# A change to a kernel

A Trainium2 kernel in raw Bass. Each change is traced through the code before it is run; then its result is given, and at the end why.

## The inputs

From the reference program:

~~~python
D_MODEL = 1024
BATCH = 1
SEQ = 256
DEPTH = 2
CHUNK = 64
N_A_LAYERS = DEPTH // 2
N_B_LAYERS = DEPTH - N_A_LAYERS
EPS = 1e-6
MA_HEADS = 8
MA_QK = 64
MA_V = D_MODEL // MA_HEADS
MA_CONV = 4
MA_QK_COLS = 2 * MA_HEADS * MA_QK
MA_PROJ = MA_QK_COLS + 2 * D_MODEL + 2 * MA_HEADS
SB_HEADS = 16
SB_DIM = D_MODEL // SB_HEADS
SB_BLOCK = 128
PEER_HEADS = 8
PEER_NKEYS = 128
PEER_EXPERTS = PEER_NKEYS * PEER_NKEYS
PEER_QDIM = 256
PEER_TOPK = 16
PEER_BLOCK = 128
PLE_DIM = 256
N_MIXERS = 2
D_FF = 2816
FFN_HALF = 0.5
MLA_HEADS = 16
MLA_Q_RANK = 512
MLA_KV_RANK = 256
MLA_NOPE = 64
MLA_ROPE = 32
MLA_V = 64
ROPE_THETA = 10000.0
FOX_HEADS = 16
FOX_HEAD_DIM = 64
Q_BLOCK = 128
N_MLA_LAYERS = (DEPTH + N_MIXERS - 1) // N_MIXERS
N_FOX_LAYERS = DEPTH // N_MIXERS
_drawn_inputs = setup_inputs
def setup_inputs(seed=0):
    out = dict(first_inputs(seed))
    for name, value in second_inputs(seed + 1).items():
        if name != "x":
            out[name + "_2"] = value
    return out
def setup_inputs(seed=0):
    import zlib
    import numpy as np
    out = dict(_drawn_inputs(seed))
    spreads = {}
    factors = {'ada_b': 3.315,
     'norm_mix_g': 6.409,
     'norm_ffn_g': 4.495,
     'ma_hnorm_g': 7.991,
     'kv_ada_b': 8.0,
     'kv_norm_g': 8.0,
     'k_norm_g': 8.0,
     'sb_q_norm_g': 8.0,
     'mla_g_q_lat_2': 3.612,
     'mla_g_qn_2': 3.76,
     'mla_g_kn_2': 3.477,
     'fox_g_qn_2': 3.949,
     'fox_g_kn_2': 3.056,
     'g_ple_2': 5.648}
    for name, (base, spread) in spreads.items():
        noise = np.random.default_rng([zlib.crc32(name.encode()), seed]).standard_normal(out[name].shape)
        drawn = base * np.exp(spread * noise) if base else spread * noise
        out[name] = __import__('jax').numpy.asarray(drawn.astype(out[name].dtype))
    for name, factor in factors.items():
        out[name] = (out[name] * factor).astype(out[name].dtype)
    return out
~~~

## The kernel

This version passes the check below. Parts that the changes do not touch are left out, as marked.

~~~python
import math
from contextlib import ExitStack
import numpy as np
import concourse.bass as bass
from concourse import mybir
F32 = mybir.dt.float32
F32R = mybir.dt.float32r
I32 = mybir.dt.int32
U32 = mybir.dt.uint32
ALU = mybir.AluOpType
ACT = mybir.ActivationFunctionType
AX = mybir.AxisListType
P = 128
S = 256
NT = S // P
D = 1024
KD = D // P
TW = 512
EPS = 1e-6
HUGE = 3.0e38
MASKED = 1.0e30
MH, MQK, MV = 8, 64, 128
SH, SD = 16, 64
PH, PK, PTOP = 8, 128, 16
PSLOTS = PH * PTOP
FF = 2816
FB = FF // P
AH = 16
MLA_Q, MLA_KV, NOPE, ROPE, AV = 512, 256, 64, 32, 64
MLA_D = NOPE + ROPE
FOX_D = 64
HG = 4
RING = 6
UNIT = 2 * TW
# ... lines 35 to 41 stand in the diff
    ctx = ExitStack()
    with ctx:
        def sb(name, shape, dt=F32):
            return ctx.enter_context(nc.sbuf_tensor("sb_" + name, shape, dt))
        def sem(name):
            return ctx.enter_context(nc.semaphore(name))
        X = sb("x", [P, NT, D])
        H = sb("h", [P, NT, D])
        xt_at = nc.sbuf_base
        XT = (sb("xT_hi", [P, KD, S], F32R), sb("xT_lo", [P, KD, S], F32R))
        XTF = nc.alloc_sbuf_tensor_at("sb_xT_whole", [P, 2 * KD * S], F32, offset=xt_at)
        MOD = sb("mod", [P, 6 * D])
        GAIN = sb("gain", [P, 2, D])
        w_at = nc.sbuf_base
        W = sb("w", [P, RING, UNIT])
# ... lines 57 to 61 left out
        KVMOD = sb("kvmod", [P, 2 * D])
# ... lines 63 to 67 left out
        after = sb("after", [P, P])
# ... lines 69 to 96 left out
        def part(start, *shape, of=None):
            n = int(np.prod(shape))
            assert start + n <= ARENA, (start, shape)
            v = (A if of is None else of)[:, start:start + n]
            if len(shape) == 2:
                v = v.rearrange("p (a b) -> p a b", b=shape[1])
            elif len(shape) == 3:
                v = v.rearrange("p (a b c) -> p a b c", b=shape[1], c=shape[2])
            elif len(shape) == 4:
                v = v.rearrange("p (a b c e) -> p a b c e", b=shape[1], c=shape[2], e=shape[3])
            return v
# ... lines 108 to 110 left out
        def modulation(c):
            if c < 24:
                at_ = c % 12 * TW
                return MOD[:, at_:at_ + TW], c % 12 in (2, 3, 8, 9)
            return KVMOD[:, (c - 24) * TW:(c - 23) * TW], c >= 26
# ... lines 116 to 127 left out
        def linear(name, kc, tiles, width, out, fetch=None, root=None, soft=False, x=XT, of=None):
            stage("linear", weights=name, kc=kc, tiles=tiles, width=width, out=out, fetch=fetch, root=root, soft=soft,
# ... lines 130 to 141 left out
        def model_prep(gain, soft=True, row=False):
            prep((lambda t: X[:, t, :], KD, gain, 0, 0), soft=soft, row=row)
        def model_norm(gain, shift=None, scale=None, ada=()):
            norm(lambda t: X[:, t, :], D, gain, shift, scale, ada=ada)
        def mod(i):
            return MOD[:, i * D:(i + 1) * D]
        def copy_to(dst, width=TW):
            return lambda t, j: ("copy", dst[:, t, j * width:(j + 1) * width])
        def residual(gate):
            return lambda t, j: ("residual", X[:, t, j * TW:(j + 1) * TW],
                                 None if gate is None else gate[:, j * TW:(j + 1) * TW])
        def ffn(name, gain, soft=True):
            model_prep(gain, soft=soft, row=True)
            stage("ffn", weights=name, soft=True)
# ... lines 156 to 158 left out
        m_o = part(6160, NT, D)
        m_h = part(8208, NT, D)
        stage("linearT", weights="ma_w_qk", tiles=2, dst=m_qk, soft=True)
        linear("ma_w_vo", KD, 4, TW, lambda t, j: ("copy by ACT", m_v[:, t, 4 * j:4 * j + 4, 0:MV]) if j < 2
               else ("sigmoid", m_o[:, t, (j - 2) * TW:(j - 1) * TW]))
        stage("gates", weights="ma_w_g", groups=2, m=MH, ada=(6, 7, 8))
# ... lines 165 to 170 left out
        stage("linearT", weights="peer_w_q0", tiles=4, dst=(part(0, 16, S, of=AR), part(4096, 16, S, of=AR)), soft=True)
        stage("subkeys", weights="sub_keys0", soft=True)
# ... lines 173 to 177 left out
        gains.append(("norm_ffn_g1", D))
        def embed(i):
            model_prep(f"g_ple{i}")
            e_g, e_p = part(0, NT, D), part(2048, NT, 256)
# ... lines 182 to 184 left out
            linear(f"ple_proj{i}", 2, 2, TW,
                   lambda t, j: ("residual", X[:, t, j * TW:(j + 1) * TW], e_g[:, t, j * TW:(j + 1) * TW]),
# ... lines 187 to 193 left out
        a_kn = MOD[:, 0:2 * D].rearrange("p (t n) -> p t n", t=NT)
        a_v = MOD[:, 2 * D:4 * D].rearrange("p (t n) -> p t n", t=NT)
# ... lines 196 to 200 left out
        stage("attend", qT=a_qT, kT=a_kT, dk=MLA_D, begun=1, soft=True,
              probs=[part(3 * TW * g, 3 * TW) for g in range(4)], probT=[KVMOD[:, 0:3 * TW], part(6144, 3 * TW)],
# ... lines 203 to 207 left out
        model_prep("g_mix_1", row=True)
        f_k = part(0, NT, D)
        f_q = part(2048, NT, AH, FOX_D + 1)
        f_v = part(4128, NT, D)
        f_qT, f_kT = part(6176, AH, S), part(10272, AH, S)
        stage("fox_in", soft=True, sources=[("fox_w_in", n) for n in range(8, 16)] + [("fox_w_in", n) for n in range(4)] +
              [("fox_w_g", 0)] + [("fox_w_in", n) for n in (*range(4, 8), *range(16, 24))])
        stage("attend", qT=f_qT, kT=f_kT, dk=FOX_D + 1, begun=2, soft=True,
              probs=[part(x, 3 * TW) for x in (0, 1536, 14368, 15904)], probT=[KVMOD[:, 0:3 * TW], MOD[:, D:D + 3 * TW]],
              v=lambda s, h: f_v[:, s, h * AV:(h + 1) * AV])
        linear("fox_w_o", KD, 2, TW, residual(None), soft=True)
        ffn("ffn2_1", "g_ffn2_1")
        embed(1)
        stage_done = sem("stage_done")
# ... lines 222 to 227 stand in the diff
        decay_moved = sem("decay_moved")
        stored = sem("stored")
        w_loaded = [sem(f"w_loaded{q}") for q in range(RING)]
        unit_used = sem("unit_used")
        hi_ready = sem("hi_ready")
        lo_ready = sem("lo_ready")
        names = ["bank_ready", "bank_free0", "bank_free1", "rms_ready", "h_ready", "sq_ready", "sum_ready", "scaled_ready",
                 "turned", "turned_taken0", "turned_taken1",
                 "gates_in", "log_in", "log_out", "scan_ready", "rowsT_ready", "rows_taken", "floor_ready",
                 "decay_spread", "exponent_ready", "exp_ready", "scores_ready", "scores_taken", "probs_ready", "pv_ready",
                 "pv_taken", "max_ready", "probsT_ready",
                 "probsT_taken0", "probsT_taken1", "conv_ready",
                 "hidden_gate", "hidden_silu", "hidden_raw",
                 "x_added", "chunk_turned", "chunk_hi", "chunk_lo", "root_ready", "rs_ready", "diag_ready", "rs_spread",
                 "row_ready", "gains_turned", "gates_scaled", "hidden_hi", "hidden_ready",
                 "cond_ready", "angles_ready", "sines_ready", "key_roots", "keys_ready", "roped", "decay_ready", "h_in_psum", "top_shifted", "top_exp", "picked",
# ... lines 244 to 250 left out
        SEM = {n: sem(n) for n in names}
        row_loaded = [sem(f"row_loaded{q}") for q in range(ROWS)]
# ... lines 253 to 319 left out
        for st in STAGES:
# ... lines 321 to 332 left out
        for st, after_ in zip(STAGES, STAGES[1:] + [{}]):
# ... lines 334 to 336 left out
        for n, st in enumerate(STAGES):
# ... lines 338 to 362 left out
        for st in STAGES[1:]:
            groups.append(groups[-1] + (not st.get("soft")))
        def at(st, name, n=0):
# ... lines 366 to 368 left out
        def loaded(r):
            return row_loaded[r % ROWS], 16 * (r // ROWS + 1)
# ... lines 371 to 410 left out
                        best=more(heads, PTOP), best_at=more(heads * PTOP).bitcast(U32),
                        row=more(heads * PTOP).bitcast(U32), col=more(heads * PTOP).bitcast(U32),
                        rowf=more(heads * PTOP), colf=more(heads * PTOP),
                        exp_row=more(heads * PTOP), exp_col=more(heads * PTOP), sums=more(heads))
        SCORE = part(12288, 16, PK)
        LATE_SCORE = PS[:, 4:8, :].rearrange("p a b -> p (a b)")
        PICK_FIRST = picking(0, SCORE, part(0, PH, PTOP * PTOP), part(4096, PH, PTOP, PTOP), A[:, 10240:12288])
        PICK_SECOND = picking(1, LATE_SCORE.rearrange("p (b c) -> p b c", c=PK),
                              LATE_SCORE.rearrange("p (b c) -> p b c", c=PTOP * PTOP),
                              LATE_SCORE.rearrange("p (h a b) -> p h a b", a=PTOP, b=PTOP), WHF[:, 2048:4096])
        def pick_half(t, half):
            both = PS[:, 5:7, :].rearrange("p a b -> p (a b)")
            return picking(t, w_score, both.rearrange("p (b c) -> p b c", c=PTOP * PTOP),
                           both.rearrange("p (h a b) -> p h a b", a=PTOP, b=PTOP), WHF[:, 4096:5120],
# ... lines 425 to 431 stand in the diff
        WEIGHTS = part(16896, NT, PSLOTS)
        EXPERTF = part(17152, NT, PSLOTS)
        LISTED = part(17408, NT, PSLOTS).bitcast(I32)
        w_kT = XTF[:, 0:2048].rearrange("p (a b) -> p a b", b=S)
        w_v = XTF[:, 2048:4096].rearrange("p (a b) -> p a b", b=D)
        w_xT = WHF[:, 0:1024].rearrange("p (a b) -> p a b", b=P)
        w_xqT = WHF[:, 4096:5120].rearrange("p (a b) -> p a b", b=P)
        w_k, w_q = WHF[:, 1024:2048], WHF[:, 2048:3072]
        w_k2, w_q2 = WHF[:, 3072:4096], WHF[:, 4096:5120]
        w_qT = WHF[:, 3072:4096].rearrange("p (a b) -> p a b", b=P)
        w_log, w_lost = WHF[:, 0:1024], WHF[:, 1024:2048]
        w_att = [WHF[:, 2048:3072], WHF[:, 4096:5120]]
        w_query = WHF[:, 1024:2048].rearrange("p (a b) -> p a b", b=TW)
        w_queryT = WHF[:, 2048:4096].rearrange("p (a b) -> p a b", b=P)
# ... lines 446 to 471 left out
        f_l, f_e, f_c = (MOD[0:16, n * S:(n + 1) * S] for n in range(3))
# ... lines 473 to 487 left out
        r_ang = small[:, 64:128]
        r_turn = small[:, 128:192]
        r_cs = small[:, 192:256]
# ... lines 491 to 493 left out
        q_squares = [x[:, 0:AH * MLA_D] for x in (KVMOD, MOD[:, 4 * D:6 * D])]
# ... lines 495 to 500 left out
        rope_loaded = sem("rope_loaded")
        gains_loaded = sem("gains_loaded")
# ... lines 503 to 505 left out
        def split_hi(act, st, q, turn=0):
# ... lines 507 to 514 left out
        def upper_part(act, st, q, turn=0):
# ... lines 516 to 519 left out
        def split_lo(dve, st, q, turn=0):
# ... lines 521 to 523 left out
        def lower_part(eng, e, st, q, turn=0):
# ... lines 525 to 530 left out
        def _(sp):
            def load(st, n, pos, turn):
                sp.wait_ge(unit_used, turn * RING + pos + 1)
                src = d[st["weights"]][n] if isinstance(n, int) else \
                    d[st["weights"]][bass.ds(n, 1)].rearrange("a p n -> (a p) n")
                sp.dma_start(W[:, pos % RING, 0:st["floats"]], src).then_inc(w_loaded[pos % RING], 16)
            for st in STAGES:
                units, pos = st["units"], st["unit0"]
                turns = units // RING if units >= 2 * RING and not st.get("sources") else 0
                if turns:
                    with sp.Fori(0, turns) as i:
                        for q in range(RING):
                            load(st, i * RING + q, pos + q, i)
                for q in range(turns * RING, units):
                    if st.get("sources"):
                        name, n = st["sources"][q]
                        sp.wait_ge(unit_used, pos + q + 1)
                        sp.dma_start(W[:, (pos + q) % RING, 0:st["floats"]], d[name][n]
                                     ).then_inc(w_loaded[(pos + q) % RING], 16)
                    else:
                        load(st, q, pos + q, 0)
                for n, (name, idx, floats) in enumerate(st.get("loads", ())):
                    sp.wait_ge(unit_used, pos + n + 1)
                    sp.dma_start(W[:, (pos + n) % RING, 0:floats], d[name][idx]
                                 ).then_inc(w_loaded[(pos + n) % RING], 16)
                for n, c in enumerate(st.get("ada", ())):
# ... lines 557 to 563 stand in the diff
                                     d["ada_w0"][4 * c + u] if c < 12 else d["ada_w1"][4 * (c - 12) + u]
                                     ).then_inc(w_loaded[pos % RING], 16)
            sp.wait_ge(stage_done, 4 * (groups[-1] + 1))
            sp.dma_start(d["out"], X[:, :, :]).then_inc(stored, 16)
            sp.wait_ge(stored, 16)
        @block.gpsimd
        def _(pool):
            pool.memset(ident[:, :], 0.0)
            pool.memset(ones[:, :], 1.0)
            pool.memset(never[:, :], 0.0)
            pool.memset(causal[:, :], 0.0)
            pool.memset(zrow[:, :].bitcast(F32), 0.0)
            pool.memset(warm[:, :].bitcast(F32), 1.0)
            pool.memset(groups_sum[:, :], 0.0)
            pool.memset(eps[:, :], EPS)
# ... lines 579 to 600 left out
            pool.drain().then_inc(consts_ready, 1)
            pool.memset(own_column[:, :, :], 0.0)
            pool.drain()
            pool.affine_select(out=own_column[:, :, :], in_=own_column[:, :, :], compare_op=ALU.not_equal, fill=1.0,
                               base=0, pattern=[[1, 32], [-1, 32]], channel_multiplier=0)
            pool.drain().then_inc(consts_ready, 1)
            def weave(st):
                def claim(name, count):
                    pool.wait_ge(SEM[name], count)
                    pool.sem_inc(SEM["claimed"], 1)
                for r in range(8 * PSLOTS):
                    w, n = r // PSLOTS, r % PSLOTS
                    layer, t, kind = window(w)
                    if kind == 0 and w and n in ((0,) if w == 2 else (0, PSLOTS // 2)):
                        claim("picked", at(st, "picked", {2: 1, 4: 2, 6: 4}[w] + (n > 0)))
                    if kind and n == 0:
                        claim("listed", w // 2 + 1)
# ... lines 618 to 625 stand in the diff
                pool.wait_ge(SEM["key_roots"], at(st, "key_roots", 1))
                for t in range(NT):
                    root = rs[:, t * AH:(t + 1) * AH].unsqueeze(2)
                    for lo, hi, x in source(t):
                        ins = pool.tensor_tensor(k(t)[:, :, lo:hi], x, root.to_broadcast([P, AH, hi - lo]), ALU.mult)
                ins.then_inc(SEM["keys_ready"], 1)
            def mla_in(st):
                keys_scaled(st, lambda t: a_k[:, t, :, :], lambda t: (
                    (0, NOPE, a_kn[:, t, :].rearrange("p (h e) -> p h e", e=NOPE)),
                    (NOPE, MLA_D, r_pe[:, t, :].unsqueeze(1).to_broadcast([P, AH, ROPE]))))
            def fox_in(st):
                k = lambda t: f_k[:, t, :].rearrange("p (h e) -> p h e", e=FOX_D)
                keys_scaled(st, k, lambda t: ((0, FOX_D, k(t)),))
            for st in STAGES:
# ... lines 640 to 662 left out
        def _(pe):
            mm, tr = nc.tensor.matmul, nc.tensor.transpose
            pe.wait_ge(consts_ready, 1)
# ... lines 666 to 968 left out
            def weave(st):
                def gather(w, k):
                    layer, t, kind = window(w)
                    if w == 0 and k == 4:
                        pe.wait_ge(gains_loaded, 16 * (len(column_gains) + 10))
                        for n, x in enumerate((mod(1), KVMOD[:, D:2 * D], mod(0), KVMOD[:, 0:D])):
# ... lines 975 to 977 left out
                        tr(PS[:, 3, 0:88], w_gains[0:88, :], ident[0:88, 0:88]).then_inc(SEM["gains_turned"], 1)
                    if kind == 0:
                        if k == 8:
                            pe.wait_ge(SEM["picked"], at(st, "picked", (0, 1, 3, 5)[w // 2]))
                            tr(PS[:, 2, 0:P], EXPERTF[:, t, :], ident[:, :]).then_inc(SEM["list_turned"], 1)
                        return
                    if k == 0:
                        pe.wait_ge(SEM["weights_ready"], w // 2 + 1)
                        tr(PS[:, 2, P:2 * P], WEIGHTS[:, t, :], ident[:, :]).then_inc(SEM["weights_turned"], 1)
                        if w // 2:
                            pe.wait_ge(SEM["mix_taken"], w // 2)
                    if k % 8 == 0:
                        pe.wait_ge(SEM["wide_ready"], 4 * (w // 2) + k // 8 + 1)
                    for g in range(TICK):
                        pe.wait_ge(*loaded(w * PSLOTS + TICK * k + g))
# ... lines 993 to 999 stand in the diff
                def chain(t):
                    turns, cols, units = 14 * t, 12 * t, st["unit0"] + len(st["loads"]) // NT * t
                    def turned(src, jobs=2):
                        nonlocal turns
                        for b in range(jobs):
                            if turns >= 2:
                                pe.wait_ge(SEM["tile_taken"], turns - 1)
                            for c in range(4):
                                ins = tr(PS[:, 3 + turns % 2, c * P:(c + 1) * P],
                                         src[:, (4 * b + c) * P:(4 * b + c + 1) * P], ident[:, :])
                            ins.then_inc(SEM["tile_turned"], 1)
                            turns += 1
                    def column(x=w_xT):
                        nonlocal cols, units
# ... lines 1014 to 1232 left out
        def _(act):
# ... lines 1234 to 1238 left out
                act.dma_start(GAIN[:, n % 2, 0:width], d[name].partition_broadcast(P)).then_inc(gain_loaded[n % 2], 16)
            act.dma_start(ccol[:, :], d["c"]).then_inc(cond_loaded, 16)
            for c0, c1, name in ((0, 12, "ada_b0"), (12, 24, "ada_b1"), (24, 28, "kv_ada_b")):
                for b in range(2):
                    act.dma_start(PARTIAL[SUMS + c0:SUMS + c1, b, :], d[name].rearrange("(c n) -> c n", n=TW)
                                  ).then_inc(bias_loaded, 16)
            load_gain(0)
            act.wait_ge(cond_loaded, 16)
            f(ccol[:, :], ccol[:, :], ACT.Silu).then_inc(SEM["cond_ready"], 1)
            act.dma_start(bias8[0:MH, :], d["ma_b_if"]).then_inc(inputs_loaded, 16)
            act.dma_start(bias16[:, :], d["fox_b_f"]).then_inc(inputs_loaded, 16)
            act.dma_start(m_cw, d["conv_w"]).then_inc(inputs_loaded, 16)
            act.dma_start(posi[:, :], d["positions"]).then_inc(rope_loaded, 16)
            for n, name in enumerate(("mla_g_qn", "mla_g_kn")):
# ... lines 1253 to 1260 stand in the diff
                if st.get("ahead"):
                    for q in range(st["ahead"]["split_before"]):
                        upper_part(act, st["ahead"], q)
            def prep(st):
                n = 0
                if st["woven"]:
                    act.wait_ge(SEM["picked"], at(st, "picked"))
                    ahead(st)
                for p in st["parts"]:
                    for c in range(p["chunks"]):
                        act.wait_ge(SEM["chunk_turned"], at(st, "chunk_turned", n + 1))
                        f(XT[0][:, p["xt"] + c, :], PS[:, st["bank0"] + n % 4, n // 4 * S:(n // 4 + 1) * S], ACT.Copy,
                          scale=gain_cols[:, p["gain"] + c:p["gain"] + c + 1]).then_inc(SEM["chunk_hi"], 1)
                        n += 1
# ... lines 1275 to 1287 left out
            def linear(st):
# ... lines 1289 to 1291 left out
                for q in range(per):
                    split_hi(act, st, q)
                for j in range(st["tiles"]):
                    for q in range((j + 1) * per, min((j + 2) * per, st["units"])):
                        split_hi(act, st, q)
                    if j == st["tiles"] - 1:
                        ahead(st)
                    if j == 0:
                        roots_spread(st, 0)
                        if st["root"] is not None:
                            act.wait_ge(SEM["rs_ready"], at(st, "rs_ready"))
                    for t in range(NT):
                        what, dst, *_ = st["out"](t, j)
                        if what in ("sigmoid", "copy by ACT") or (what == "copy" and t == 0):
                            if t == 0:
# ... lines 1307 to 1312 stand in the diff
                            func = ACT.Sigmoid if what == "sigmoid" else ACT.Copy
                            if st["root"] is None:
                                ins = f(dst, src, func)
                            else:
                                ins = f(dst, src, func, scale=tok_rs[:, 2 * st["root"] + t:2 * st["root"] + t + 1])
                            ins.then_inc(SEM[f"bank_free{t}"], 1)
                    if j == 0 and st["fetch"]:
                        act.wait_ge(SEM["side_turned"], at(st, "side_turned", 1))
                        f(st["fetch"][2][0], PS[:, 0, :].rearrange("p (a b) -> p a b", b=S), ACT.Copy
                          ).then_inc(SEM["side_hi"], 1)
            def linearT(st):
                parts_ = isinstance(st["dst"], tuple)
                for q in range(4):
                    split_hi(act, st, q)
                for j in range(st["tiles"]):
                    for q in range(4 * j + 4, min(4 * j + 8, st["units"])):
                        split_hi(act, st, q)
                    for b in range(0, 4, 1 if parts_ else 2):
                        n = 4 * j + b
                        if b == 3:
                            act.wait_ge(unit_used, used(st["unit0"] + 4 * j + 3))
                        else:
                            act.wait_ge(SEM["bank_ready"], at(st, "bank_ready", 3 * j + b + 1))
                        f((st["dst"][0] if parts_ else st["dst"])[:, n, :], PS[:, n % 8, 0:S], ACT.Copy
                          ).then_inc(SEM["turned_taken0"], 1)
            def log_sigmoid_in(m, pre, a, e):
                f(a[0:m, :], pre[0:m, :], ACT.Abs)
                act.drain()
                f(e[0:m, :], a[0:m, :], ACT.Exp, scale=-1.0)
# ... lines 1342 to 1348 stand in the diff
                f(g_i[0:MH, :], PS[0:MH, 0, 0:S], ACT.Identity, bias=bias8[0:MH, 0:1])
                f(g_f[0:MH, :], PS[0:MH, 1, 0:S], ACT.Identity, bias=bias8[0:MH, 1:2])
                act.drain().then_inc(SEM["gates_in"], 1)
                log_sigmoid_in(MH, g_f, g_t, g_e)
                modulations(st)
                act.wait_ge(SEM["rowsT_ready"], at(st, "rowsT_ready", 1))
                f(m_floor, PS[:, 3, 0:NT * MH].rearrange("p (a b) -> p a b", b=MH), ACT.Exp
                  ).then_inc(SEM["floor_ready"], 1)
            def taken(st, jobs):
                n = 0
                for _, chunks, width, dst in jobs:
                    for t in range(NT):
                        for c0 in range(0, chunks, 4):
                            if n % 2 == 0 or isinstance(dst, tuple):
                                c1 = min(c0 + 4, chunks)
                                act.wait_ge(SEM["turned"], at(st, "turned", n + 1))
                                f((dst[0] if isinstance(dst, tuple) else dst)[0:width, c0:c1, t * P:(t + 1) * P],
                                  PS[0:width, n % 8, 0:(c1 - c0) * P].rearrange("p (a b) -> p a b", b=P),
                                  ACT.Copy).then_inc(SEM["turned_taken0"], 1)
                            n += 1
            def split_ahead(st):
                if st["next"]:
                    for q in range(st["next"]["split_before"]):
                        upper_part(act, st["next"], q)
            def turn(st):
                split_ahead(st)
                taken(st, st["jobs"])
            def norm(st):
# ... lines 1377 to 1383 stand in the diff
                    act.drain()
                    f(rms[:, t:t + 1], ss[:, t:t + 1], ACT.Sqrt, scale=1.0 / w, bias=eps[:, 0:1]
                      ).then_inc(SEM["rms_ready"], 1)
                modulations(st)
                split_ahead(st)
                taken(st, [(None, w // P, P, XT)])
            def headnorm(st):
                if st["gain"] + 1 < len(gains):
                    load_gain(st["gain"] + 1)
                n, m = st["heads"] * st["hd"], NT * st["heads"]
                src = st["sides"][0][0]
                for t in range(NT):
                    f(H[:, t, 0:n], heads_of(src, t, n), ACT.Square).then_inc(SEM["sq_ready"], 1)
                act.wait_ge(SEM["sum_ready"], at(st, "sum_ready", NT))
# ... lines 1398 to 1453 left out
            def weave(st):
# ... lines 1455 to 1457 left out
                def gather(w, k):
                    layer, t, kind = window(w)
# ... lines 1460 to 1476 left out
                    if w == 0 and k == 4:
                        act.wait_ge(SEM["gains_turned"], 1)
# ... lines 1479 to 1502 left out
                def chain(t):
                    turns, cols, units = 14 * t, 12 * t, st["unit0"] + len(st["loads"]) // NT * t
                    def stats(n):
                        act.wait_ge(SEM["x_ready"], 2 * t + n + 1)
                        f(H[:, t, :], X[:, t, :], ACT.Square, accum_out=ss[:, ROOT:ROOT + 1])
                        act.drain()
                        f(rms[:, ROOT:ROOT + 1], ss[:, ROOT:ROOT + 1], ACT.Sqrt, scale=1.0 / D, bias=eps[:, 0:1]
# ... lines 1510 to 1634 left out
            def mla_in(st):
# ... lines 1636 to 1676 left out
                block_taken(st, 6, 0, a_v[:, 0, TW:D], 2)
            def fox_in(st):
# ... lines 1679 to 1686 left out
                block_taken(st, 1, 0, f_k[:, 0, TW:D], 0)
# ... lines 1688 to 1714 left out
                block_taken(st, 5, 0, f_v[:, 0, TW:D], 0)
# ... lines 1716 to 1768 left out
            for st in STAGES:
# ... lines 1770 to 1772 left out
                if st["kind"] in ("weave", "ffn", "mlstm") or \
                        st["kind"] == "linear" and st["weights"].startswith("ple_gate"):
# ... lines 1775 to 1778 left out
        def _(dve):
            v = nc.vector
            tt, ts, stt, cp = v.tensor_tensor, v.tensor_scalar, v.scalar_tensor_tensor, v.tensor_copy
            dve.wait_ge(consts_ready, 1)
            def rope_angles():
                half = ROPE // 2
                dve.wait_ge(rope_loaded, 16 * 4)
                cp(r_pos, posi[:, :])
                dve.drain()
                ang = r_ang.rearrange("p (c t n) -> p c t n", c=2, n=half)
                turns = r_turn.rearrange("p (c t n) -> p c t n", c=2, n=half)
                for t in range(NT):
                    ts(ang[:, 1, t, :], r_freq, r_pos[:, t:t + 1], None, ALU.mult)
                dve.drain()
                ts(turns[:, 1, :, :], ang[:, 1, :, :], 1.0 / (2 * math.pi), None, ALU.mult)
                dve.drain()
                cp(r_int, r_turn[:, 32:64])
                dve.drain()
                cp(r_turn[:, 32:64], r_int)
                dve.drain()
                big = 6.28125
                stt(ang[:, 1], turns[:, 1], -big, ang[:, 1], ALU.mult, ALU.add)
                dve.drain()
                stt(ang[:, 1], turns[:, 1], -(2 * math.pi - big), ang[:, 1], ALU.mult, ALU.add)
                dve.drain()
                ts(ang[:, 0], ang[:, 1], math.pi / 2, None, ALU.add)
                dve.drain()
                for above, sign in ((ALU.is_gt, -1.0), (ALU.is_lt, 1.0)):
                    ts(r_turn, r_ang, -sign * math.pi, sign * 2 * math.pi, above, ALU.mult)
                    dve.drain()
# ... lines 1809 to 1815 stand in the diff
                        lower_part(dve, nc.vector, st["ahead"], q)
            def prep(st):
                n = 0
                for p in st["parts"]:
                    for c in range(p["chunks"]):
                        dve.wait_ge(SEM["chunk_hi"], at(st, "chunk_hi", n + 1))
                        stt(XT[1][:, p["xt"] + c, :], PS[:, st["bank0"] + n % 4, n // 4 * S:(n // 4 + 1) * S],
                            gain_cols[:, p["gain"] + c:p["gain"] + c + 1], XT[0][:, p["xt"] + c, :].bitcast(F32),
                            ALU.mult, ALU.subtract).then_inc(SEM["chunk_lo"], 1)
                        n += 1
                if not st["woven"]:
                    ahead(st)
                for m, p in enumerate(st["parts"]):
                    r = slice(2 * p["root"], 2 * p["root"] + 2)
                    dve.wait_ge(SEM["root_ready"], at(st, "root_ready", m + 1))
                    v.reciprocal(tok_rs[:, r], tok_rms[:, r]).then_inc(SEM["rs_ready"], 1)
                dve.drain()
                if st["row"]:
                    for t in range(NT):
                        ins = ts(f_diag[:, t, :], ident[:, :], tok_rs[:, t:t + 1], None, ALU.mult)
                    ins.then_inc(SEM["diag_ready"], 1)
            def pool_split(st):
                if st["turned"] and st.get("split_before"):
                    dve.wait_ge(lo_ready, st["split0"] + st["split_before"])
            def linear(st):
                per = st["kc"] // 2
                pool_split(st)
                for q in range(per):
                    split_lo(dve, st, q)
# ... lines 1845 to 1850 stand in the diff
                        what, dst, *gate = st["out"](t, j)
                        if what == "residual" or (what == "copy" and t == 1):
                            if t == 0:
                                dve.wait_ge(SEM["bank_ready"], at(st, "bank_ready", j + 1))
                            else:
                                dve.wait_ge(unit_used, used(st["unit0"] + (j + 1) * per - 1))
                            src = PS[:, st["pairs"][j % PAIRS][t], 0:st["width"]]
                            if what == "copy":
                                if len(dst.shape) == 3:
                                    src = src.rearrange("p (a b) -> p a b", b=dst.shape[2])
                                if st["root"] is None:
                                    ins = cp(dst, src)
                                else:
                                    ins = ts(dst, src, tok_rs[:, 2 * st["root"] + t:2 * st["root"] + t + 1], None, ALU.mult)
# ... lines 1865 to 1969 left out
            def headnorm(st):
                heads, hd, times = st["heads"], st["hd"], st["times"]
                n, m, src = heads * hd, NT * heads, st["sides"][0][0]
                for t in range(NT):
                    dve.wait_ge(SEM["sq_ready"], at(st, "sq_ready", t + 1))
                    v.tensor_reduce(out=ss[:, t * heads:(t + 1) * heads],
                                    in_=H[:, t, 0:n].rearrange("p (h e) -> p h e", e=hd), axis=AX.X, op=ALU.add
                                    ).then_inc(SEM["sum_ready"], 1)
                r = rs[:, 0:m]
                dve.wait_ge(SEM["rms_ready"], at(st, "rms_ready", 1))
                v.reciprocal(r, rms[:, 0:m])
                dve.drain()
                for t in range(NT):
                    x = heads_of(src, t, n).rearrange("p (h e) -> p h e", e=hd)
                    tt(x, x, r[:, t * heads:(t + 1) * heads].unsqueeze(2).to_broadcast([P, heads, hd]), ALU.mult)
                dve.drain()
                gain_wait(st)
                for t in range(NT):
                    x = heads_of(src, t, n)
                    tt(x, x, GAIN[:, st["gain"] % 2, 0:n], ALU.mult)
                dve.drain()
                for t in range(NT):
# ... lines 1992 to 1998 stand in the diff
                        dve.drain()
                        ins = stt(m_conv[:, b, back:S], m_qk[:, b, 0:S - back], m_cw[:, b, 3 - back:4 - back],
                                  m_conv[:, b, back:S], ALU.mult, ALU.add)
                    ins.then_inc(SEM["conv_ready"], 1)
            def mlstm(st):
                def exponent(h):
                    b = h % 2
                    dve.wait_ge(SEM["decay_spread"], at(st, "decay_spread", h + 1))
                    for s in range(2):
                        cols = slice(0, S) if s == 0 else slice(S, S + P)
                        src = PS[:, b, 0:S] if s == 0 else PS[:, b, P:S]
                        stt(m_w[:, b, cols], src, -1.0,
                            m_rT[:, s, h:h + 1].to_broadcast([P, S if s == 0 else P]), ALU.mult, ALU.add)
                    dve.drain()
# ... lines 2013 to 2082 left out
            def chosen(st, b, n):
# ... lines 2084 to 2095 left out
                for place, half, out in ((b["rowf"], 0, b["exp_row"]), (b["colf"], 1, b["exp_col"])):
# ... lines 2097 to 2101 left out
                    v.tensor_reduce(out=out.rearrange("p (h k) -> p h k", k=PTOP), in_=hot, axis=AX.X, op=ALU.add)
# ... lines 2103 to 2108 left out
                v.tensor_reduce(out=b["sums"], in_=b["best"], axis=AX.X, op=ALU.add)
# ... lines 2110 to 2116 left out
                best_halves(PICK_FIRST)
                dve.wait_ge(unit_used, used(STAGES[st["n"] - 1]["unit0"]))
                best_pairs(PICK_FIRST)
                chosen(st, PICK_FIRST, 0)
            def weave(st):
                def pick(b, n):
                    best_halves(b)
                    best_pairs(b)
                    chosen(st, b, n)
                def gather(w, k):
                    layer, t, kind = window(w)
                    if kind == 0:
                        if k == 0:
                            dve.wait_ge(SEM["h_in_psum"], w // 2 + 1)
# ... lines 2131 to 2137 stand in the diff
                        if k == 20:
                            dve.wait_ge(SEM["list_turned"], w // 2 + 1)
                            cp(LISTED[:, t, :].rearrange("p (j g) -> p j g", g=4),
                               PS[:, 2, 0:P].rearrange("p (g j) -> p j g", g=4)).then_inc(SEM["listed"], 1)
                    elif k == 0:
                        dve.drain().then_inc(SEM["dots_ready"], 1)
                        dve.wait_ge(SEM["gelu_ready"], w // 2 + 1)
                        tt(WEIGHTS[:, t, :], GELU[:, t, :], GATE[:, t, :], ALU.mult).then_inc(SEM["weights_ready"], 1)
                        dve.wait_ge(SEM["weights_turned"], w // 2 + 1)
                        if w // 2:
                            dve.wait_ge(SEM["mix_free"], w // 2 * PSLOTS)
                        if w == 1:
                            dve.wait_ge(consts_ready, 2)
                        turned = PS[:, 2, P:2 * P].rearrange("p (g j) -> p j g", g=4)
# ... lines 2152 to 2157 left out
                def last_mix_in():
                    dve.wait_ge(SEM["mix_free"], 4 * PSLOTS)
                    for c in range(2):
# ... lines 2161 to 2163 left out
                        tt(X[:, 1, cols], X[:, 1, cols], H[:, 1, cols], ALU.add).then_inc(SEM["x_ready"], 1)
                def mix_in(t, layer):
                    dve.wait_ge(SEM["mix_free"], (2 * layer + t + 1) * PSLOTS)
                    tt(H[:, t, :], PS[:, 0:2, :].rearrange("p a b -> p (a b)"), mod(5) if layer else GATE0, ALU.mult
                       ).then_inc(SEM["mix_taken"], 1)
                    dve.drain()
                    tt(X[:, t, :], X[:, t, :], H[:, t, :], ALU.add).then_inc(SEM["x_ready"], 1)
                def chain(t):
                    x, h, nb = X[:, t, :], H[:, t, :], t + 1
# ... lines 2173 to 2177 left out
                    def norm(shift, scale):
                        k = st["gain"]
                        g = GAIN[:, k % 2, 0:D]
# ... lines 2181 to 2206 left out
                    for n, y in enumerate((w_k2, w_q2)):
                        dve.wait_ge(SEM["head_squares"], 2 * t + n + 1)
                        ins = v.tensor_reduce(out=ss[:, n * SH:(n + 1) * SH], in_=y.rearrange("p (h e) -> p h e", e=SD),
                                              axis=AX.X, op=ALU.add)
# ... lines 2211 to 2272 left out
            def sums(st, n, src, dst, width):
                dve.wait_ge(SEM["sq_ready"], at(st, "sq_ready", n))
                return v.tensor_reduce(out=dst, in_=src.rearrange("p (h e) -> p h e", e=width), axis=AX.X, op=ALU.add)
# ... lines 2276 to 2279 left out
            def rope_tables():
                dve.wait_ge(SEM["sines_ready"], 1)
                cs = r_cs.rearrange("p (c t n) -> p c t n", c=2, t=NT)
# ... lines 2283 to 2316 left out
            def mla_in(st):
# ... lines 2318 to 2351 left out
                block_taken(st, 6, a_v[:, 1, TW:D], 2, 13)
            def fox_in(st):
# ... lines 2354 to 2359 left out
                block_taken(st, 1, f_k[:, 1, TW:D], 0, 7)
# ... lines 2361 to 2385 left out
                block_taken(st, 5, f_v[:, 1, TW:D], 0, 24)
            def shifted(st, g):
# ... lines 2388 to 2397 left out
                v.tensor_reduce(out=nmax[:, 0:HG], in_=early, axis=AX.X, op=ALU.max, negate=True)
                v.tensor_reduce(out=nmax[:, HG:2 * HG], in_=late, axis=AX.X, op=ALU.max, negate=True)
# ... lines 2400 to 2440 left out
            def ffn(st):
# ... lines 2442 to 2457 left out
                for c in range(2):
                    for t in range(NT):
                        x = X[:, t, c * TW:(c + 1) * TW]
# ... lines 2461 to 2469 left out
def kernel(**inputs):
# ... lines 2471 to 2481 left out
    def swiglu(w_in, w_out):
        g, u, down = blocks(w_in[:, :FF]), blocks(w_in[:, FF:]), w_out.reshape(FB, P, D)
# ... lines 2484 to 2492 left out
    for i in range(2):
# ... lines 2494 to 2500 left out
        t[f"peer_u{i}"] = a["peer_u"][i]
        t[f"peer_v{i}"] = a["peer_v"][i]
# ... lines 2503 to 2512 left out
    t["ma_w_qk"] = tiles(w[:, :D], TW)
    t["ma_w_vo"] = tiles(w[:, D:3 * D], TW)
    t["ma_w_g"] = np.concatenate([padded(w[:, 3 * D:3 * D + MH]), padded(w[:, 3 * D + MH:])])
# ... lines 2516 to 2535 left out
    t["fox_w_in"] = tiles(w[:, :3 * D], TW)
    t["fox_w_g"] = padded(w[:, 3 * D:])
# ... lines 2538 to 2549 left out
    d["out"] = nc.dram_tensor("out_0", (P, NT, D), F32, kind="ExternalOutput").ap()
# ... lines 2551 to 2553 left out
    return np.ascontiguousarray(out.transpose(1, 0, 2)).reshape(1, S, D)
~~~

## The check

Each version is built for the chip and then run in the instruction-level simulator with its race detector on. The run must end, and the outputs must be finite and agree with the reference within bounds. A version can fail by a data race, a semaphore race, a deadlock, NaN or inf, wrong values, a read of memory that it has not written, or a refusal by the build. The simulator fills memory that was never written with NaN and refuses most reads of bytes that still belong to an earlier tile. The race detector takes semaphore waits and drains, with what follows from them, as order. Queue order serves between TensorE's matmuls and transposes, except in the row-tile case below; on another engine it does not order a compute instruction's write after an earlier compute instruction's read, whatever the distance. It also counts as data races, when nothing orders them, two engines on one PSUM bank and 32-partition quadrant, reads included; two matmuls from different row tiles of one tiling mode into one bank and quadrant; and two Pool instructions in which different Q7 cores both read or both write the same 16 partitions, the cores being counted from each operand's start partition. A wait on an engine's compute instruction covers its earlier compute instructions. Most reads of SBUF or PSUM bytes last written under another tensor's name are refused, padding included.

## Change 1, to the kernel above

~~~diff
--- before.py
+++ after.py
@@ -35,7 +35,7 @@
 PAIRS = 3
 AHEAD = 1
 EARLY = 3
-ROWS = 12
+ROWS = 16
 TICK = 4
 TICKS = PSLOTS // TICK
 def build(nc, d):
@@ -222,6 +222,7 @@
         consts_ready = sem("consts_ready")
         inputs_loaded = sem("inputs_loaded")
         cond_loaded = sem("cond_loaded")
+        x_loaded = sem("x_loaded")
         gain_loaded = [sem("gain_loaded0"), sem("gain_loaded1")]
         bias_loaded = sem("bias_loaded")
         fetched = sem("fetched")
@@ -425,7 +426,10 @@
                            half * PH // 2, PH // 2)
         GATE = part(18176, NT, PSLOTS)
         EXPERT = part(17920, NT, PSLOTS).bitcast(I32)
-        ROW = part(0, ROWS, D)
+        ROW = part(0, 12, D)
+        def row_at(r):
+            n = r % ROWS
+            return ROW[:, n, :] if n < 12 else (KVMOD if n < 14 else MOD)[:, n % 2 * D:(n % 2 + 1) * D]
         WIDE = part(12288, 32, 4, 32)
         DOTS = part(16384, NT, PSLOTS)
         GELU = part(16640, NT, PSLOTS)
@@ -557,7 +561,7 @@
                     for u in range(KD // 2):
                         pos = st["ada0"] + 4 * n + u
                         if pos == RING:
-                            sp.dma_start(X[:, :, :], d["x"]).then_inc(inputs_loaded, 16)
+                            sp.dma_start(X[:, :, :], d["x"]).then_inc(x_loaded, 16)
                         if pos >= RING:
                             sp.wait_ge(unit_used, pos + 1)
                         sp.dma_start(W[:, pos % RING, :],
@@ -618,8 +622,10 @@
                     if r >= ROWS:
                         before_, n_ = (r - ROWS) // PSLOTS, (r - ROWS) % PSLOTS
                         claim("mix_free" if before_ % 2 else "expert_free", before_ // 2 * PSLOTS + n_ + 1)
+                    if r == 12:
+                        claim("gains_turned", 1)
                     pool.indirect_dma_start(
-                        ROW[:, r % ROWS, :], None, d[("peer_v" if kind else "peer_u") + str(layer)],
+                        row_at(r), None, d[("peer_v" if kind else "peer_u") + str(layer)],
                         bass.IndirectOffsetOnAxis(ap=(LISTED if kind else EXPERT)[:, t, n:n + 1], axis=0)
                     ).then_inc(row_loaded[r % ROWS], 16)
             def keys_scaled(st, k, source):
@@ -993,7 +999,7 @@
                     for c in range(2):
                         for g in range(TICK):
                             ins = mm(PS[32 * g:32 * g + 32, c, :], WIDE[:, k, g, :],
-                                     ROW[:, (w * PSLOTS + TICK * k + g) % ROWS, c * TW:(c + 1) * TW],
+                                     row_at(w * PSLOTS + TICK * k + g)[:, c * TW:(c + 1) * TW],
                                      start=k == 0, stop=k == TICKS - 1)
                             if c == 1:
                                 ins.then_inc(SEM["mix_free"], 1)
@@ -1253,8 +1259,6 @@
                 act.dma_start(r_gain[:, n * ROPE:(n + 1) * ROPE], d[name][NOPE:MLA_D].partition_broadcast(P)
                               ).then_inc(rope_loaded, 16)
             act.dma_start(r_freq, d["rope_freq"].partition_broadcast(P)).then_inc(rope_loaded, 16)
-            act.wait_ge(SEM["angles_ready"], 1)
-            f(r_cs, r_ang, ACT.Sin).then_inc(SEM["sines_ready"], 1)
             def load_table(func):
                 f(unread[:, :], eps[:, :], func)
             def ahead(st):
@@ -1307,6 +1311,9 @@
                                 act.wait_ge(SEM["bank_ready"], at(st, "bank_ready", j + 1))
                             else:
                                 act.wait_ge(unit_used, used(st["unit0"] + (j + 1) * per - 1))
+                            if st["weights"] == "ma_w_vo" and (t, j) == (0, 2):
+                                act.wait_ge(SEM["angles_ready"], 1)
+                                f(r_cs, r_ang, ACT.Sin).then_inc(SEM["sines_ready"], 1)
                             src = PS[:, st["pairs"][j % PAIRS][t], 0:st["width"]]
                             if len(dst.shape) == 3:
                                 src = src.rearrange("p (a b) -> p a b", b=dst.shape[2])
@@ -1342,7 +1349,7 @@
                 act.drain()
                 f(e[0:m, :], e[0:m, :], ACT.Ln, bias=1.0).then_inc(SEM["log_out"], 1)
             def gates(st):
-                act.wait_ge(inputs_loaded, 16 * 4)
+                act.wait_ge(inputs_loaded, 16 * 3)
                 for g in range(st["groups"]):
                     split_hi(act, st, g)
                 act.wait_ge(unit_used, used(st["unit0"] + st["groups"] - 1))
@@ -1377,7 +1384,8 @@
                 if st["gain"] + 1 < len(gains):
                     load_gain(st["gain"] + 1)
                 if st["n"] == 0:
-                    act.wait_ge(inputs_loaded, 16 * 4)
+                    act.wait_ge(consts_ready, 1)
+                    act.wait_ge(x_loaded, 16)
                 w = st["width"]
                 for t in range(NT):
                     f(st["dst"](t), st["src"](t), ACT.Square, accum_out=ss[:, t:t + 1])
@@ -1809,7 +1817,6 @@
                     tt(r_ang, r_ang, r_turn, ALU.add)
                     dve.drain()
                 ts(r_ang, r_ang, 3.1415925, -3.1415925, ALU.min, ALU.max).then_inc(SEM["angles_ready"], 1)
-            rope_angles()
             def ahead(st):
                 if st.get("ahead"):
                     for q in range(st["ahead"]["split_before"]):
@@ -1845,6 +1852,8 @@
                 for j in range(st["tiles"]):
                     for q in range((j + 1) * per, min((j + 2) * per, st["units"])):
                         split_lo(dve, st, q)
+                    if st["weights"] == "ma_w_vo" and j == 0:
+                        rope_angles()
                     if j == st["tiles"] - 1:
                         ahead(st)
                     for t in range(NT):
@@ -1992,7 +2001,7 @@
                     x = heads_of(src, t, n)
                     tt(x, x, times[:, t, :], ALU.mult)
             def conv(st):
-                dve.wait_ge(inputs_loaded, 16 * 4)
+                dve.wait_ge(inputs_loaded, 16 * 3)
                 for b in range(8):
                     ts(m_conv[:, b, :], m_qk[:, b, :], m_cw[:, b, 3:4], None, ALU.mult)
                     for back in (1, 2, 3):
@@ -2131,7 +2140,7 @@
                         for n in range(TICK * k, TICK * k + TICK):
                             r = w * PSLOTS + n
                             dve.wait_ge(*loaded(r))
-                            x = ROW[:, r % ROWS, :]
+                            x = row_at(r)
                             v.tensor_tensor_reduce(out=x, in0=x, in1=PS[:, 0:2, :].rearrange("p a b -> p (a b)"), scale=1.0, scalar=0.0, op0=ALU.mult,
                                                    op1=ALU.add, accum_out=DOTS[:, t, n:n + 1]
                                                    ).then_inc(SEM["expert_free"], 1)
~~~

### Trace

1. Hunks in order.
 - `ROWS` goes from 12 to 16. It sets the `row_loaded` list, `r % ROWS` and the claims.
 - New semaphore `x_loaded`.
 - `ROW` stays `part(0, 12, D)`. `row_at` adds slots 12, 13 in `KVMOD` and 14, 15 in `MOD`.
 - SP's X load increments `x_loaded`.
 - Pool claims `gains_turned` at r == 12 and gathers into `row_at(r)`.
 - PE's mixing matmul reads `row_at`.
 - ACT's Sin leaves the start-up code for stage `ma_w_vo`, at (t, j) = (0, 2).
 - The `inputs_loaded` waits in `gates` and `conv` fall from 64 to 48. `norm` of stage 0 waits for `consts_ready` 1 and `x_loaded` 16.
 - DVE's `rope_angles()` moves into the linear `ma_w_vo`, j == 0.
 - DVE's dot product reads `row_at`.

2. Slot addresses. n = 11 gives ROW columns 11264:12288, and `WIDE = part(12288, ...)` begins just there. n = 12 gives KVMOD[:, 0:1024], n = 13 KVMOD[:, 1024:2048], n = 14 MOD[:, 0:1024], n = 15 MOD[:, 1024:2048]. KVMOD is `[P, 2 * D]` and MOD `[P, 6 * D]`, both F32, so the four are distinct and in bounds. The PE slice `[:, c * TW:(c + 1) * TW]` of a [128, 1024] view is 512 columns, one bank of output. No SBUF is added.

3. Ring arithmetic. `wait_ge(*loaded(r))` uses `row_loaded[r % 16]` at `16 * (r // 16 + 1)`: r = 0 waits 16, r = 16 waits 32, r = 1023 waits 1024 on slot 15. One DMA is in flight per semaphore if reuse is claimed.
 - r = 16: before_ = 0, n_ = 0, `expert_free` 1.
 - r = 143: before_ = 0, n_ = 127, `expert_free` 128.
 - r = 144: before_ = 1, n_ = 0, `mix_free` 1.
 - r = 272: before_ = 2, `expert_free` 129.
 - r = 1023: r - 16 = 1007, before_ = 7, n_ = 111, `mix_free` 3 * 128 + 112 = 496.

 PE increments `mix_free` once per row, on the c == 1 matmul. The c == 0 matmuls of the tick precede it on TensorE, whose matmuls complete in program order, as the Trainium skill's TensorE page says. Each release therefore names the last reader of the slot's previous row.

4. First use of slots 12 to 15. Do the new DMAs overwrite live modulation? PE at w == 0, k == 4 loops over `(mod(1), KVMOD[:, D:2 * D], mod(0), KVMOD[:, 0:D])`, exactly the four kilocolumn blocks reused. It ends with `tr(PS[:, 3, 0:88], w_gains...).then_inc(SEM["gains_turned"], 1)`. Pool waits for that before r == 12; r = 13, 14, 15 follow in Pool's stream. A wait on PE's instruction covers the earlier PE reads.
 Later readers: `mix_in` uses `mod(5)` (columns 5120:6144) or `GATE0`, neither in 0:2048. The calls of the chain's `norm(shift, scale)` are left out. The shift and scale of the mixer and of kv are what PE turned into columns, which fits their rows being dead afterwards.

5. Does this wait close a cycle? DVE's gather(0, 3) needs rows 12 to 15; they need Pool past the claim; the claim needs PE's gather(0, 4). PE at w == 0 has kind 0: ticks 0 to 3 hold no row wait in printed lines, and the `picked` wait comes only at k == 8. At k == 4 PE waits for `gains_loaded`, whose DMAs are in lines left out.
 Could a chain step sit between PE ticks 3 and 4 and need DVE beyond its tick 3? `chain(t)` starts with ACT's `x_ready` wait `2 * t + n + 1`. `x_ready` in window 0 could come only from `mix_in(0, 0)`, which waits for `mix_free` 128, produced in window 1. So a chain cannot be active in window 0. DVE's rows 0 to 11 do not need the claim. PE reaches tick 4 independently, and the cycle stays open.

6. `claimed` now receives one more claim for `gains_turned` and four fewer ring claims. No printed line waits on it. `gains_turned` itself has one increment; ACT and Pool both wait for 1, so no ambiguous value arises.

7. After the weave, `a_kn = MOD[:, 0:2 * D]` and `q_squares` in KVMOD are written by ACT or DVE. The last row readers are PE matmuls counted by `mix_free` 512, which `last_mix_in` on DVE waits for before X becomes ready. The MLA projections use X, so those writes follow. The names MOD and KVMOD are kept, and every DVE or PE read of a slot follows its own DMA under the same name.

8. X load. Former `inputs_loaded` contributors: X, bias8, bias16 and m_cw, 64. With X removed the remaining three give 48, matching `16 * 3` in `gates` and `conv`. ACT reads X first in `norm` at n == 0, after `x_loaded` 16. DVE's printed norm input follows ACT's `rms_ready`, so X is ordered for it too. An unseen wait for 64 would hang; the printed waits are all changed.

9. Removed wait `angles_ready` on ACT. It had implied `consts_ready`, since DVE waits for that first. ACT's first printed use of a Pool constant is `bias=eps[:, 0:1]` in norm, now behind `act.wait_ge(consts_ready, 1)`. The start-up Silu reads only ccol. `load_table` also reads eps, but its printed kinds are weave, ffn, mlstm and ple_gate, none of them stage 0. `consts_ready` reaches 2 from the same Pool queue after a drain, so a wait for 1 is met in order.

10. Moved rope. DVE waits for `rope_loaded` 64: posi, two r_gain loads, r_freq, four DMAs. At j == 0 `rope_angles()` depends on nothing from ACT but its start-up DMAs, and ends by incrementing `angles_ready`. ACT waits for it at (0, 2), reached because j = 2 is the sigmoid branch and t == 0 passes `what in ("sigmoid", ...)`. By then DVE needs only its own queue and `split_lo`, fed by ACT's earlier `split_hi` calls for units up to those of j = 3. DVE can always reach j == 0, so no circle.
 Sin is issued once. Its reader `rope_tables` waits for `sines_ready`; its call lies in lines left out, with MLA the natural place. The operands stay clamped to ±3.1415925. `small[:, 64:256]` holds r_ang, r_turn and r_cs; another tenant in the first stages is not visible.

11. A shared table switch: Sin before Sigmoid costs a table load only, as the Trainium skill's ScalarE page describes table sets, with no effect on values. Five more semaphores are made; the total cannot be formed from printed lines, against the 256 on the core, of which some are reserved.

12. Weighing. No printed line leads to a failure. The riskiest new access is Pool's gather into KVMOD and MOD at r = 12 to 15, closed by `claim("gains_turned", 1)`, with the deadlock question closed by the absence of PE row waits in window 0. Residual doubt lies in hidden readers of mod(0) or mod(1), the source of `gains_loaded`, tenants of `small`, and the semaphore total. The forecast is that the version passes.

Verdict before the run: it passes the check (chance of passing: 77 in 100).

### Result

The version passed the check. It also gave the right result on a Trainium2 chip.

## Why change 1 passed

A near version failed with a data race:

~~~text
RaceCondition: Single-core race (core 0)
READ(sb_eps) without proper synchronization with prior op WRITE(sb_eps) which is Pool instruction #12, but this READ is only synchronized with Pool instructions through #4.
Prior Instruction I-1105 :  PL Memset out=[dt.float32@sb_eps_set:[[1, 128], [1, 1]]] mode=Const constant=897988541 
Current Instruction I-13460 : ACT Activation out=[dt.float32@sb_rms_set:[[64, 128], [1, 1]]] in=[dt.float32@sb_ss_set:[[64, 128], [1, 1]], dt.float32@sb_eps_set:[[1, 128], [1, 1]], 0.0009765625, 0] func=ActivationFunctionType.Sqrt  update:S[rms_ready]++1
~~~

From that version to this one:

~~~diff
--- before.py
+++ after.py
@@ -1385,4 +1385,5 @@
                     load_gain(st["gain"] + 1)
                 if st["n"] == 0:
+                    act.wait_ge(consts_ready, 1)
                     act.wait_ge(x_loaded, 16)
                 w = st["width"]
~~~

The move of the rope work deletes ACT's start-up `act.wait_ge(SEM["angles_ready"], 1)`. DVE begins with `dve.wait_ge(consts_ready, 1)` and raised `angles_ready` only afterwards. The old wait therefore also ordered ACT behind Pool's `pool.memset(eps[:, :], EPS)` and the drain that increments `consts_ready`.

Stage 0's norm reads that constant in `bias=eps[:, 0:1]`, and `x_loaded` says nothing about Pool. The line that keeps the order is `act.wait_ge(consts_ready, 1)` before `act.wait_ge(x_loaded, 16)`.

The near version lacks only that line. Its message names the pair: the Pool Memset of `sb_eps` (I-1105, Pool instruction #12) and ACT's Activation I-13460, a Sqrt with scale 0.0009765625 = 1/1024 that updates `rms_ready`. ACT was synchronized with Pool only through #4.

The deciding rule is stated in the check: semaphore waits and drains, with what follows from them, are order. The Trainium skill's overview agrees that engines synchronize only through semaphores.

The other new risk, Pool gathering into `KVMOD` and `MOD`, is held by `claim("gains_turned", 1)` at r == 12, after PE's loop over those blocks, whose body is left out. A version without that claim is not run.

The trace in hindsight. Step 9 decided it: it saw that the deleted wait had carried `consts_ready` for ACT, and closed the `eps` read with the added line, which is the pair the near run names. Step 12 ranked the row gather as riskiest; step 5 closes its deadlock question on printed lines except for where chain steps may stand and the source of `gains_loaded`.

No step's conclusion is false, but step 8 wrongly calls DVE's norm input printed: the only DVE wait for `rms_ready` that is printed is the one in `headnorm`. Steps 4, 5, 7, 8, 10 and 11 lean on left-out lines: the chain's norm calls, the source of `gains_loaded` and the writers of `x_ready`, the MLA writes, stage 0's DVE norm, the `rope_tables` call and other uses of `small`, and the rest of the semaphores.

The pass settles the semaphore total, any hidden wait for 64 on `inputs_loaded`, and hidden readers of the reused blocks, for this check; the chip run gave the right result too.

To carry over. When a cross-engine wait is deleted or moved later, list every order it carried indirectly, constants written by a third engine included, and find the wait that now orders the first read of each.
